# A change to a kernel

A Trainium2 kernel in raw Bass. Each change is traced through the code before it is run; then its result is given, and at the end why.

## The inputs

From the reference program:

~~~python
D_MODEL = 2048
BATCH = 1
SEQ = 256
DEPTH = 1
POOL_WIDTH = D_MODEL // 2
POOL_WINDOWS = (2, 4, 8, 16)
N_POOL_GROUPS = len(POOL_WINDOWS)
POOL_GROUP = POOL_WIDTH // N_POOL_GROUPS
N_Q_HEADS = 16
N_KV_HEADS = 4
GROUP = N_Q_HEADS // N_KV_HEADS
HEAD_DIM = D_MODEL // N_Q_HEADS
NSA_WIDTH = N_Q_HEADS * HEAD_DIM
KV_WIDTH = N_KV_HEADS * HEAD_DIM
CMP_BLOCK = 32
CMP_STRIDE = 16
CMP_HIDDEN = 2 * HEAD_DIM
SEL_BLOCK = 64
N_SEL = 16
WINDOW = 512
Q_BLOCK = 128
ROPE_THETA = 10000.0
EPS = 1e-6
NEG = -1e30
FORCE = 1e6
N_BRANCHES = 2
IN_SPLITS = (POOL_WIDTH, POOL_WIDTH, NSA_WIDTH, KV_WIDTH, KV_WIDTH, KV_WIDTH, KV_WIDTH,
             KV_WIDTH, KV_WIDTH, NSA_WIDTH, 3 * N_Q_HEADS)
D_IN = sum(IN_SPLITS)
CHUNK = 64
N_MEM = 256
N_BRANCH = 3
D_CONV = D_MODEL // 2
CONV_WIDTH = 31
ATTN_HEAD_DIM = 64
D_ATTN = D_MODEL // 2
N_ATTN_HEADS = D_ATTN // ATTN_HEAD_DIM
LEFT_CHUNKS = 8
BAND = LEFT_CHUNKS + 1
MAX_REL = 256
N_MEM_HEADS = 4
D_MEM = D_MODEL // 2
def setup_inputs(seed=0):
    out = dict(first_inputs(seed))
    for name, value in second_inputs(seed + 1).items():
        if name != "x":
            out[name + "_2"] = value
    return out
def setup_inputs(seed=0):
    import zlib
    import numpy as np
    out = dict(_drawn_inputs(seed))
    spreads = {}
    factors = {'cmp_pe_k': 8.0,
     'cmp_w1_k': 2.922,
     'cmp_w2_k': 2.794,
     'cmp_pe_v': 6.514,
     'b_merge': 8.0,
     'mem_norm_g_2': 8.0,
     'gate_b_2': 4.125,
     'conv_b_2': 14.578,
     'conv_ln_b_2': 29.385,
     'rel_bias_2': 25.253,
     'ffn_conv_b_2': 11.954,
     'conv_ln_g_2': 8.0,
     'ffn_norm_g_2': 4.615}
    for name, (base, spread) in spreads.items():
        noise = np.random.default_rng([zlib.crc32(name.encode()), seed]).standard_normal(out[name].shape)
        drawn = base * np.exp(spread * noise) if base else spread * noise
        out[name] = __import__('jax').numpy.asarray(drawn.astype(out[name].dtype))
    for name, factor in factors.items():
        out[name] = (out[name] * factor).astype(out[name].dtype)
    return out
~~~

## The kernel

This version passes the check below. Parts that the changes do not touch are left out, as marked.

~~~python
from contextlib import ExitStack
import numpy as np
import concourse.bass as bass
from concourse import mybir
F32 = mybir.dt.float32
F32R = mybir.dt.float32r
ALU = mybir.AluOpType
ACT = mybir.ActivationFunctionType
AX = mybir.AxisListType
P = 128
T = 256
D = 2048
KD = D // P
POOL_WIDTH = 1024
HEADS, KV_HEADS, HEAD_DIM = 16, 4, 128
KV_WIDTH = KV_HEADS * HEAD_DIM
CMP_BLOCK, CMP_STRIDE = 32, 16
N_CMP = (T - CMP_BLOCK) // CMP_STRIDE + 1
N_BLOCKS = KV_HEADS * N_CMP
N_GATES = 3 * HEADS
EPS = 1e-6
NEG = -1e30
D_CONV, CONV_WIDTH = 1024, 31
D_ATTN, A_HEADS, A_DIM, CHUNK, MAX_REL = 1024, 16, 64, 64, 256
N_MEM, M_HEADS, M_DIM = 256, 4, 256
D_FF = 5632
FFN_TAPS = 3
UNIT = 256
TILE_K = 8
WIDE, WIDE_K = 512, 4
C_UPOOL = 0
C_GPOOL = C_UPOOL + POOL_WIDTH
C_Q = C_GPOOL + POOL_WIDTH
C_KC = C_Q + D
C_VC = C_KC + KV_WIDTH
C_KS = C_VC + KV_WIDTH
C_VS = C_KS + KV_WIDTH
C_KW = C_VS + KV_WIDTH
C_VW = C_KW + KV_WIDTH
C_GNSA = C_VW + KV_WIDTH
# ... lines 41 to 46 left out
C2_QM = C2_V + D_ATTN
# ... lines 48 to 68 left out
        at, n = CONST_AT[name]
# ... lines 70 to 101 left out
SIGNALS = """
    w_hi w_lo w_lo_first tile
    h_sq h_ms norm_col h_apply h_hi h_lo
# ... lines 105 to 117 stand in the diff
    d_const0 d_const d_vec d_xin0 d_xin1 d_xin2 d_xin3 d_raw0 d_raw1 d_raw2 d_w2k d_w2v
# ... lines 119 to 121 left out
SLOTS = 3
# ... lines 123 to 127 left out
def two_blocks(nc, A, out):
    with ExitStack() as ctx:
        S = {name: ctx.enter_context(nc.semaphore(name)) for name in SIGNALS.split()}
        KB = 1024
# ... lines 132 to 135 left out
        def at(name, kb, shape, dt=F32):
            names[0] += 1
            size = 4 * int(np.prod(shape[1:]))
            assert kb * KB + size <= ARENA, (name, kb, size)
            return nc.alloc_sbuf_tensor_at(f"{name}_{names[0]}", shape, dt, offset=base + int(kb * KB)).ap()
# ... lines 141 to 146 stand in the diff
        stats = at("stats", 206.25, [P, 128])
# ... lines 148 to 157 left out
        def halves(bank):
            return bank[:, :].rearrange("p (c t) -> p c t", c=2)
        def pair(x, j):
            return x[:, 2 * j:2 * j + 2, :]
        class Split:
            def __init__(self, name, kb_hi, kb_lo, nk, made, n=T, pad=0):
# ... lines 164 to 179 stand in the diff
        x_rows, out_rows = by_rows(A["x_rows"]), by_rows(out)
        x2_dram = nc.dram_tensor("x2_scratch", (P, 2 * D), F32).ap().rearrange("p (o n) -> p o n", o=2)
        wide_cols = lambda c: slice(c * WIDE, (c + 1) * WIDE)
        x_sb = at("x", RC, [P, KD, T])
        x_squares = at("x_squares", RA, [P, KD, T])
        sq = [at("sq", 184 + 2 * i, [P, 2, T]) for i in range(2)]
        sumsq, rstd = at("sumsq", 188, [P, T]), at("rstd", 189, [P, T])
        h = Split("h", RA, RA + 16, KD, lambda k: ("h_lo", k // 2 + 1))
        q1 = at("q", RB, [P, HEADS, T])
        k_sel, k_win = at("k_sel", RB + 16, [P, KV_HEADS, T]), at("k_win", RB + 20, [P, KV_HEADS, T])
# ... lines 190 to 197 stand in the diff
        kc_t = at("kc", 182.25, [P, KV_HEADS, 16])
# ... lines 199 to 201 left out
        w2_sb = [at("w2k", 190, [P, 2, HEAD_DIM]), at("w2v", 191, [P, 2, HEAD_DIM])]
# ... lines 203 to 209 stand in the diff
        pooled = [Split("pooled", 191.375, 193.375, 2, lambda k: ("pooled_lo", 1))]
# ... lines 211 to 219 left out
        x2_scaled = [at("x2_scaled", (168, 180)[i], [P, 2, WIDE]) for i in range(2)]
        mtmp = [at("merge_tmp", 172 + 4 * i, [P, 2, WIDE]) for i in range(2)]
        msq = [*sq, at("mem_normed", 192, [P, 2, T]), at("mem_normed", 199.5 + 264 * 4 / KB, [P, 2, T])]
        mem_sb = at("mem", RC, [P, KD, T])
        mn = Split("mn", RA, RA + 16, KD, lambda k: ("mn_lo", k // 2 + 1))
        x1 = at("x1", RD, [P, 2, D])
        xn = Split("xn", RB, RB + 16, KD, lambda k: ("turned_lo", KD + k + 1))
        k_mem, v_mem = at("k_mem", RC, [P, 8, T]), at("v_mem", RC + 8, [P, 2, D_ATTN])
        glu = at("glu", RD, [P, 8, PAD + T])
        cy = at("conv_y", RA + 24, [P, 8, T])
        yc = Split("yc", RX, RX + 8, 8, lambda k: ("yc_lo", k // 2 + 1))
# ... lines 231 to 241 left out
        qm = at("q_mem", RA + 8, [P, 8, T])
# ... lines 243 to 257 left out
        units, tiles, FIRST, LAST = [], [], {}, {}
        uses = []
        def unit(name, i, w, rows, col, moving, form="channel", n=UNIT):
            nk = (rows[1] - rows[0]) // P
            view = (w.rearrange("p (k n) -> p k n", n=n) if form == "narrow"
                    else w[rows[0]:rows[1], col:col + n].rearrange("(k p) n -> p k n", p=P))
            step = {UNIT: TILE_K, WIDE: WIDE_K}.get(n, nk)
            FIRST[name, i] = len(tiles)
            for a in range(0, nk, step):
                tiles.append((view[:, a:min(a + step, nk), :], len(units), a))
            LAST[name, i] = len(tiles) - 1
            units.append((name, i, moving, form, n, len(uses)))
            uses.extend((len(units) - 1, o) for o in range(2 if n == WIDE or form == "joint" else 1))
        w_in, w_in2, rows = A["w_in"], A["w_in_2"], (0, D)
        w1 = [A["cmp_w1_" + s].rearrange("l d f -> (l d) f") for s in "kv"]
        for s, col in enumerate((C_KC, C_VC)):
# ... lines 274 to 280 stand in the diff
        unit("gates", 0, A["w_gates"], rows, 0, h, "narrow", N_GATES)
# ... lines 282 to 293 stand in the diff
                unit("mix", 3, A["pool_mix"][3], (0, UNIT), 0, pooled[3])
            unit("ya", c, A["w_pool_out"], (0, POOL_WIDTH), c * WIDE, ypool, "token", WIDE)
# ... lines 296 to 308 stand in the diff
            unit("glu_a", j, w_in2, rows, C2_A + j * UNIT, xn)
# ... lines 310 to 314 left out
        for u in range(2):
            unit("v2", u, w_in2, rows, C2_V + u * WIDE, xn, "token", WIDE)
# ... lines 317 to 323 stand in the diff
        for c in range(4):
# ... lines 325 to 332 left out
        before = [("h_ms", 0), ("h_std", 0), ("split", 0), ("h_apply", 0), ("split", 1), ("h_apply", 1), ("split", 2),
                  ("h_apply", 2), ("h_apply", 3)]
        beside = [[] for _ in range(N_TILES)]
        def place(tile, name, i):
            beside[tile].append((name, i))
        for s, t in enumerate((LAST["raw", 1], LAST["cmp", 0])):
# ... lines 339 to 341 left out
            c = LAST["cmp", s]
# ... lines 343 to 348 stand in the diff
            t = LAST["rope", 11] + 4 * hd
# ... lines 350 to 391 left out
        steps = []
# ... lines 393 to 430 left out
        def lo_ready(t):
# ... lines 432 to 437 stand in the diff
            return 2 * n + o + 1 if n < 4 else 8 + 2 * (2 * (n - 4) + o + 1)
        def released(u, o):
            name, i = units[u][:2]
# ... lines 441 to 464 stand in the diff
        def turned(c, j):
# ... lines 466 to 469 left out
        def wide_bank(name, i, o):
            u = units[[u[:2] for u in units].index((name, i))]
            return main[(u[5] + o) % 3], ("tile", tile_done(name, i)) if o else ("half", wide.index((name, i)) + 1)
        block = ctx.enter_context(nc.Block())
# ... lines 474 to 479 stand in the diff
            for j in range(4):
                e.dma_start(x_sb[:, 4 * j:4 * j + 4, :], xT[:, 4 * j:4 * j + 4, :]).then_inc(S[f"d_xin{j}"], 16)
            e.dma_start(vecs, A["vecs"]).then_inc(S["d_vec"], 16)
# ... lines 483 to 495 left out
        def _(e):
            held = {}
            def chunk_there(moving, k):
                name, v = moving.made(k)
                if held.get(name, 0) < v:
                    e.wait_ge(S[name], v)
                    held[name] = v
            def three(dst, first, a, b, c, d):
                e.matmul(dst, a, b, start=first, stop=True, skip_group_check=True)
                e.matmul(dst, a, d, start=False, stop=True, skip_group_check=True)
                return e.matmul(dst, c, b, start=False, stop=True, skip_group_check=True)
            def work(t):
                _, u, a = tiles[t]
                name, i, mv, form, n, use = units[u]
                bank = main[use % 3]
                src, hi, lo = parts_of(t)
                nk = src.shape[1]
# ... lines 513 to 521 left out
# ... lines 522 to 544 stand in the diff
                    bank, tok = main[(use + o) % 3], slice(o * P, (o + 1) * P)
# ... lines 546 to 555 left out
            def joint_work(t, name, i, mv, use, hi, lo, nk, a):
                for o in range(2):
                    bank, cols = main[(use + o) % 3], slice(o * P, (o + 1) * P)
                    if o and a == 0:
                        for sig, v in released(*uses[use - 2]):
# ... lines 561 to 567 stand in the diff
                    elif t == LAST[name, i]:
                        m.then_inc(S["half"], 1)
            def h_ms(_):
# ... lines 571 to 719 left out
            def h2_val(hd):
# ... lines 721 to 726 left out
                else:
                    e.wait_ge(S["turned_lo"], 2 * KD)
# ... lines 729 to 739 stand in the diff
                        x = e.matmul(SA[:, qt * T:(qt + 1) * T], qm[:, 2 * m + i, qt * P:(qt + 1) * P], k_mem[:, 2 * m + i, :],
# ... lines 741 to 752 left out
            def hm_val(m):
                e.wait_ge(S["hm_pt"], m + 1)
# ... lines 755 to 761 stand in the diff
# ... lines 762 to 764 left out
            steps = {"h_ms": h_ms, "hid": hid_turn, "kc_mm": kc_mm, "vc_mm": vc_mm, "gate_turn": gate_turn, "h1_score": h1_score,
# ... lines 766 to 776 left out
            for o in range(2):
                for t in range(N_TILES - SLOTS, N_TILES):
                    _, u, a = tiles[t]
                    name, i, mv, form, n, use = units[u]
                    src, hi, lo = parts_of(t)
# ... lines 782 to 784 left out
        def _(e):
            def split(t):
                src, hi, _ = parts_of(t)
                e.wait_ge(S[f"d_raw{t % SLOTS}"], 16 * (t // SLOTS + 1))
                if t >= SLOTS:
                    e.wait_ge(S["tile"], t - SLOTS + 1)
                e.activation(hi, src, ACT.Copy).then_inc(S["w_hi"], 1)
            def preload_sqrt(_):
# ... lines 793 to 804 stand in the diff
                    e.wait_ge(S[full], count)
                    e.activation(dst[:, o, :], bank[:, :], ACT.Copy).then_inc(S[sig], 1)
            def v_out(i):
                wide_out("v_tok", i, (v_sel, v_win)[i], "v_tok")
# ... lines 809 to 827 stand in the diff
                e.activation(pooled[g].hi, pu, ACT.Copy).then_inc(S["pooled_hi"], 1)
# ... lines 829 to 833 left out
            def gate0_out(c):
                for o in range(2):
                    e.wait_ge(S["g0_add"], 2 * c + o + 1)
                    e.activation(th1[:, o, :], th1[:, o, :], ACT.Tanh, scale=0.5).then_inc(S["g0_tanh"], 1)
            def gate1_out(c):
                for o in range(2):
# ... lines 840 to 851 stand in the diff
                    e.activation(pair(of.hi, 2 * c + b), turned_bank(c, b), ACT.Copy).then_inc(S["turned_hi"], 2)
# ... lines 853 to 857 left out
            def m2_hi(c):
                if c == 0:
# ... lines 860 to 868 stand in the diff
                    e.wait_ge(S["glu_done"], j)
                e.activation(a_buf, z, ACT.Copy, scale=0.5).then_inc(S["a_copy"], 1)
            def g_out(j, z):
# ... lines 872 to 882 left out
            def gt_out(n):
# ... lines 884 to 893 stand in the diff
                    e.wait_ge(S[full], count)
# ... lines 895 to 897 left out
            def ff_taps(n):
                j, which = n // 2, n % 2
                dst = (fv, fg)[which][j % 2]
# ... lines 901 to 904 left out
                for i in range(2):
                    m = e.activation(dst[:, i, :], fz[which][:, i, :], ACT.Identity, bias=vec("ffn_b", k0 + i),
                                     scale=vec("ffn_w", (k0 + i) * FFN_TAPS + 2))
# ... lines 908 to 1200 left out
        def _(e):
            def split(t):
                src, hi, lo = parts_of(t)
                if t < SLOTS:
                    return
                e.wait_ge(S["w_hi"], t + 1)
                e.tensor_tensor(lo, src, hi.bitcast(F32), ALU.subtract).then_inc(S["w_lo"], 1)
# ... lines 1208 to 1214 stand in the diff
                sin = const("sin").unsqueeze(1).broadcast_to([P, 2, T])
# ... lines 1216 to 1242 stand in the diff
                        e.wait_ge(S["up_dve"], n)
                    e.tensor_tensor(dst[:, :, d:], src[:, :, d:], src[:, :, :T - d], ALU.add).then_inc(S["up_dve"], 1)
                    e.tensor_copy(dst[:, :, 0:d], src[:, :, 0:d]).then_inc(S["up_dve"], 1)
                    n += 2
                    src = dst
                rc = const("rcnt")[:, 16 * g:16 * g + 16].unsqueeze(1).broadcast_to([P, 2, 16])
                e.wait_ge(S["up_dve"], n)
                e.tensor_tensor(src[:, :, 0:16], src[:, :, 0:16], rc, ALU.mult).then_inc(S["up_dve"], 1)
                e.scalar_tensor_tensor(pu[:, :, 16:], src[:, :, 16:], 1.0 / w, pu[:, :, 16:], ALU.mult, ALU.subtract).then_inc(S["up_dve"], 1)
                e.wait_ge(S["up_dve"], n + 1)
                e.tensor_tensor(pu[:, :, 0:16], src[:, :, 0:16], pu[:, :, 0:16], ALU.subtract).then_inc(S["up_dve"], 1)
# ... lines 1254 to 1259 stand in the diff
                    k = 2 * g + c
                    e.scalar_tensor_tensor(pp[0][:, c, :], z[:, c, :], vec("pool_scale", k), pgate[:, k, :], ALU.mult,
                                           ALU.mult).then_inc(S["mix_dve"], 1)
# ... lines 1263 to 1272 left out
            def gate1_out(c):
                e.wait_ge(S["d_gate"], 32 * 5)
# ... lines 1275 to 1282 stand in the diff
                e.wait_ge(S["h1_out"], 2 * c + 2)
                e.tensor_tensor(o, o, th, ALU.mult).then_inc(S["gn_dve"], 1)
# ... lines 1285 to 1299 left out
                    e.tensor_tensor(pair(of.lo, 2 * c + b), turned_bank(c, b), v, ALU.subtract).then_inc(S["turned_lo"], 2)
# ... lines 1301 to 1322 left out
                    e.tensor_tensor(th2[:, o, :], wide_full("gt", n, o), th2[:, o, :], ALU.add).then_inc(S["gt_add"], 1)
# ... lines 1324 to 1330 left out
                        e.scalar_tensor_tensor(m, th, 1.0, z, ALU.add, ALU.mult).then_inc(S["y_dve"], 1)
                    else:
                        e.scalar_tensor_tensor(th, th, 1.0, z, ALU.add, ALU.mult).then_inc(S["y_dve"], 1)
                        e.wait_ge(S["y_dve"], y_count(n, o) - 1)
                        e.scalar_tensor_tensor(m, m, 0.5 if br == 1 else 1.0, th, ALU.mult, ALU.add).then_inc(S["y_dve"], 1)
# ... lines 1336 to 1338 left out
                    e.scalar_tensor_tensor(hres[:, o, wide_cols(c)], wide_full("wo", c, o), 0.5, x2r[c % 2][:, o, :], ALU.mult,
                                           ALU.add).then_inc(S["h_done"], 1)
# ... lines 1341 to 1347 left out
                    e.tensor_tensor(fz[n % 2][:, o, :], wide_bank("ff", n, o)[0][:, 0:T], fr[n % 2][:, o, :],
                                    ALU.add).then_inc(S["ff_add"], 1)
# ... lines 1350 to 1373 left out
            def row_rstd_of(n, rows_, squares, before_):
                e.wait_ge(S["row_sq"], squares)
                e.tensor_reduce(row_sum[n][:, rows_], row_sums[n][:, rows_, :], AX.X, ALU.add).then_inc(S["tn_sum"], 1)
                e.wait_ge(S["tn_std"], before_ + 1)
# ... lines 1378 to 1384 stand in the diff
                for j in range(8):
# ... lines 1386 to 1390 left out
                        e.tensor_tensor(pair(x_squares, j), pair(x_sb, j), pair(x_sb, j), ALU.mult).then_inc(S["h_ms"], 1)
                        n += 1
                        e.wait_ge(S["h_ms"], n)
                    e.tensor_tensor(a, a, b, ALU.add).then_inc(S["h_ms"], 1)
                    n += 1
            def h_std(_):
# ... lines 1397 to 1535 left out
                e.tensor_reduce(sumsq, cy.rearrange("p k t -> p t k"), AX.X, ALU.add).then_inc(S["cv_sum"], 1)
# ... lines 1537 to 1541 left out
                    e.scalar_tensor_tensor(v, mean, -1.0 / D_CONV, v, ALU.mult, ALU.add).then_inc(S["cv_center"], 1)
            def cv_sum2(_):
                e.wait_ge(S["cv_sq"], 1)
                e.tensor_reduce(sumsq, glu[:, :, 0:T].rearrange("p k t -> p t k"), AX.X, ALU.add).then_inc(S["cv_sum"], 1)
# ... lines 1546 to 1551 left out
                    e.tensor_tensor(v, v, rstd.unsqueeze(1).broadcast_to([P, 4, T]), ALU.mult).then_inc(S["cv_scale"], 1)
# ... lines 1553 to 1555 left out
                e.scalar_tensor_tensor(v, ln_tmp[j % 2], 1.0, v, ALU.add, ALU.mult).then_inc(S["cv_silu"], 1)
# ... lines 1557 to 1623 left out
            def fn_gain(c):
                if c == 0:
                    e.wait_ge(S["d_gain"], 16 * 5)
                for o in range(2):
# ... lines 1628 to 1634 stand in the diff
# ... lines 1635 to 1654 left out
        def _(e):
# ... lines 1656 to 1676 left out
                    e.tensor_tensor(pair(mn.lo, j), msq[j % 4], pair(mn.hi, j).bitcast(F32), ALU.subtract).then_inc(S["mn_lo"], 1)
# ... lines 1678 to 1688 left out
            def ff_out(n):
# ... lines 1690 to 1693 left out
# ... lines 1694 to 1702 stand in the diff
# ... lines 1703 to 1718 left out
    parts = {
        "norm_w": chunks(layer("norm_w")), "pool_scale": chunks(layer("pool_scale")),
        "pe_k": layer("cmp_pe_k").T, "pe_v": layer("cmp_pe_v").T,
        "mix_norm": chunks(layer("mix_norm_g_2")), "mem_norm": chunks(layer("mem_norm_g_2")),
        "conv_w": taps(layer("conv_w_2")), "conv_b": chunks(layer("conv_b_2")),
        "ln_g": chunks(layer("conv_ln_g_2")), "ln_b": chunks(layer("conv_ln_b_2")),
# ... lines 1725 to 1750 left out
~~~

## The check

Each version is built for the chip and then run in the instruction-level simulator with its race detector on. The run must end, and the outputs must be finite and agree with the reference within bounds. A version can fail by a data race, a semaphore race, a deadlock, NaN or inf, wrong values, a read of memory that it has not written, or a refusal by the build. The simulator fills memory that was never written with NaN and refuses most reads of bytes that still belong to an earlier tile.

## Change 1, to the kernel above

~~~diff
--- before.py
+++ after.py
@@ -105,13 +105,13 @@
     raw rope_swap rope_dve v_tok half kb_add kb_pad kb_hi kb_lo cmp_tanh cmp_rows cmp_turn hid w2_mm kc_sw kc_dve vc
     gate_tanh gate_rows gate_turn gate6
     h1_score h1_mask h1_exp h1_coef h1_p h1_flip h1_pt_act h1_pt_dve h1_val h1_out
-    gp_tanh gp_done up_copy up_dve pooled_hi pooled_lo mix_dve ypool_hi ypool_lo
+    gp_tanh gp_done up_dve pooled_hi pooled_lo mix_dve ypool_hi ypool_lo
     g0_add g0_tanh ya_done g1_add g1_tanh gn_tanh gn_dve o_hi o_lo yb_dve x1_done
     std rstd nm_sq nm_add nm_apply mn_hi mn_lo turn row_sq tn_sum tn_std tn_rstd x2_done x2_scaled turned_hi turned_lo
     mkv a_copy gl_tanh glu_done glu_pad qkv2
-    cv_first cv_tap cv_sum cv_center cv_sq cv_scale cv_gain cv_tanh cv_silu yc_hi yc_lo
+    right joined cv_first cv_tap cv_sum cv_center cv_sq cv_scale cv_gain cv_tanh cv_silu yc_hi yc_lo
     h2_bias h2_score h2_mask h2_exp h2_prob h2_flip h2_pt h2_val h2_out
-    gt_add gt_tanh y_dve qm ao_hi ao_lo
+    gt_add gt_tanh y_dve ao_hi ao_lo
     hm_score hm_max hm_exp hm_prob hm_flip hm_pt hm_val hm_out mo_hi mo_lo
     h_done ff_right ff_add ff_z ff_id ff_tap ff_tanh ff_gate gated_hi gated_lo down
     fn_gain fn_out_dve fn_out_act
@@ -141,6 +141,7 @@
         raw = [at("w_raw", 8 * i, [P, TILE_K * UNIT]) for i in range(SLOTS)]
         w_hi = [at("w_hi", 24 + 8 * i, [P, TILE_K * UNIT], F32R) for i in range(SLOTS)]
         w_lo = [at("w_lo", 48 + 8 * i, [P, TILE_K * UNIT], F32R) for i in range(SLOTS)]
+        w_parts = at("w_parts", 24, [P, 2, SLOTS, TILE_K * UNIT], F32R)
         RB, RA, RC, RD, RX = 72, 104, 136, 152, 168
         vecs = at("vecs", 195.5, [P, NVEC])
         consts = at("consts", 199.5, [P, NCONST])
@@ -164,16 +165,28 @@
                 self.flat_hi = at(name + "_hi", kb_hi, [P, nk * n + pad], F32R)
                 self.flat_lo = at(name + "_lo", kb_lo, [P, nk * n + pad], F32R)
                 self.hi, self.lo = (f[:, 0:nk * n].rearrange("p (k n) -> p k n", n=n) for f in (self.flat_hi, self.flat_lo))
-                self.made = made
+                self.whole = at(name + "_parts", kb_hi, [P, 2, int(kb_lo - kb_hi) * KB // 4], F32R) if kb_lo - kb_hi < 32 else None
+                self.made, self.n = made, n
+            def parts(self, k):
+                return self.whole[:, :, k * self.n:(k + 1) * self.n]
             def counted(self, made):
                 again = Split.__new__(Split)
                 again.flat_hi, again.flat_lo, again.hi, again.lo, again.made = self.flat_hi, self.flat_lo, self.hi, self.lo, made
+                again.whole, again.n = self.whole, self.n
                 return again
+        class Stacked:
+            def __init__(self, name, kb, nk, n, made):
+                self.both = at(name, kb, [P, nk, P], F32R)
+                self.hi, self.lo = self.both[:, :, 0:n], self.both[:, :, 64:64 + n]
+                self.unused = [self.both[:, :, n:64], self.both[:, :, 64 + n:P]]
+                self.made = made
         class Joint:
             def __init__(self, name, kb, nk, made):
                 self.both = at(name, kb, [P, nk, 2 * T], F32R)
                 self.hi, self.lo = self.both[:, :, 0:T], self.both[:, :, T:]
                 self.made = made
+            def parts(self, k):
+                return halves(self.both[:, k, :])
         chunked = lambda ap: ap.rearrange("(k p) t -> p k t", p=P)
         xT, memT = chunked(A["x"]), chunked(A["mem"])
         by_rows = lambda ap: ap.rearrange("(o p) n -> p o n", p=P)
@@ -190,8 +203,7 @@
         v_sel, v_win = at("v_sel", RB + 24, [P, 2, KV_WIDTH]), at("v_win", RB + 28, [P, 2, KV_WIDTH])
         raw_c = [at("kc_raw", RC, [P, KV_HEADS, T]), at("vc_raw", RC + 4, [P, KV_HEADS, T])]
         kb = at("kb", RC + 8, [P, CMP_BLOCK, N_BLOCKS])
-        kbs = [Split("kb", RD, RD + 8, CMP_BLOCK, lambda k: ("kb_lo", min(k + 2, CMP_BLOCK - 1) // 8 + 1), N_BLOCKS, P - N_BLOCKS)]
-        kbs.append(kbs[0].counted(lambda k: ("kb_lo", 5 + min(k + 2, CMP_BLOCK - 1) // 8)))
+        kbs = [Stacked("kb", RD, CMP_BLOCK, N_BLOCKS, lambda k, s=s: ("kb_lo", 4 * s + k // 8 + 1)) for s in range(2)]
         evac_tmp = [at("evac_tmp", 168 + 2 * i, [P, 2, T]) for i in range(2)]
         s_buf = [at("scores", 172 + 3.125 * i, [P, 800]) for i in range(2)]
         pt_buf = at("pT", 178.25, [P, 1024])
@@ -203,7 +215,12 @@
         kc_raw2, kc_sw = at("kc2", 192, [P, KV_HEADS, N_CMP]), at("kcsw", 192.25, [P, KV_HEADS, N_CMP])
         hid_rows = at("hid_rows", 192.5, [N_BLOCKS, T])
         gate_rows = at("gate_rows", 193.5, [N_GATES, T])
+        gate_part = at("gate_part", 172, [N_GATES, T])
         cmp_th = at("cmp_tanh", 194.5, [N_BLOCKS, T])
+        rights = {"rope": at("right", 186, [P, 2, T]), "gpool": at("right", RC + 8, [P, 2, T]), "mk": at("right", RC + 14, [P, 2, T]),
+                  "qm": at("right", RA + 24, [P, 2, T])}
+        rights["upool"], rights["gnsa"] = rights["gpool"], rights["rope"]
+        gn_z = [at("gate_nsa", 190 + 2 * i, [P, 2, T]) for i in range(2)]
         pgate = at("pool_gate", RC, [P, 8, T])
         pu = at("pool_u", 185.375, [P, 2, T])
         pp = [at("pool_sum", 187.375 + 2 * i, [P, 2, T]) for i in range(2)]
@@ -274,7 +291,7 @@
             for u in range(2):
                 unit("raw", 2 * s + u, w_in, rows, col + u * UNIT, h)
         for i in range(4):
-            unit("rope", i, w_in, rows, (C_KS, C_KW)[i // 2] + i % 2 * UNIT, h)
+            unit("rope", i, w_in, rows, (C_KS, C_KW)[i // 2] + i % 2 * UNIT, h, "joint")
         unit("cmp", 0, w1[0], (0, CMP_BLOCK * HEAD_DIM), 0, kbs[0], "blocks")
         for i in range(2):
             unit("v_tok", i, w_in, rows, (C_VS, C_VW)[i], h, "token", WIDE)
@@ -282,12 +299,12 @@
         for u in range(8):
             if u == 1:
                 unit("cmp", 1, w1[1], (0, CMP_BLOCK * HEAD_DIM), 0, kbs[1], "blocks")
-            unit("rope", 4 + u, w_in, rows, C_Q + u * UNIT, h)
+            unit("rope", 4 + u, w_in, rows, C_Q + u * UNIT, h, "joint")
         for j in range(4):
-            unit("gpool", j, w_in, rows, C_GPOOL + j * UNIT, h)
+            unit("gpool", j, w_in, rows, C_GPOOL + j * UNIT, h, "joint")
             if j >= 1:
                 unit("mix", j - 1, A["pool_mix"][j - 1], (0, UNIT), 0, pooled[j - 1])
-            unit("upool", j, w_in, rows, C_UPOOL + j * UNIT, h)
+            unit("upool", j, w_in, rows, C_UPOOL + j * UNIT, h, "joint")
         for c in range(4):
             unit("gate0", c, A["w_merge"], rows, c * WIDE, h, "token", WIDE)
             if c == 0:
@@ -296,13 +313,13 @@
         for c in range(4):
             unit("gate1", c, A["w_merge"], rows, D + c * WIDE, h, "token", WIDE)
         for c in range(8):
-            unit("gnsa", c, w_in, rows, C_GNSA + c * UNIT, h)
+            unit("gnsa", c, w_in, rows, C_GNSA + c * UNIT, h, "joint")
         for c in range(4):
             unit("yb", c, A["w_nsa_out"], rows, c * WIDE, o_split, "token", WIDE)
         for c in range(4):
             unit("wout", c, A["w_out"], rows, c * WIDE, merged, "token", WIDE)
         for u in range(4):
-            unit("mk", u, A["w_mem_kv"], rows, u * UNIT, mn)
+            unit("mk", u, A["w_mem_kv"], rows, u * UNIT, mn, "joint")
         for u in range(2):
             unit("mv", u, A["w_mem_kv"], rows, D_ATTN + u * WIDE, mn, "token", WIDE)
         for j in range(4):
@@ -317,7 +334,7 @@
         for br, (w, moving) in enumerate(((A["w_conv_out"], yc), (A["w_attn_out"], ao), (A["w_mem_out"], mo))):
             if br == 1:
                 for u in range(4):
-                    unit("qm", u, w_in2, rows, C2_QM + u * UNIT, xn)
+                    unit("qm", u, w_in2, rows, C2_QM + u * UNIT, xn, "joint")
             for c in range(4):
                 unit("gt", 4 * br + c, w_in2, rows, C2_GATES + br * D + c * WIDE, xn, "token", WIDE)
                 unit("y", 4 * br + c, w, (0, 1024), c * WIDE, moving, "token", WIDE)
@@ -343,6 +360,8 @@
             place(c + 1, "hid", s)
             place(c + 2, "kc_mm" if s == 0 else "vc_mm", 0)
             place(c + 3, "kc" if s == 0 else "vc", 0)
+        for i in range(12):
+            place(LAST["rope", i] + 1, "rope_turn", i)
         place(LAST["gates", 0] + 1, "gate_turn", 0)
         place(LAST["gates", 0] + 2, "gate_place", 0)
         for hd in range(HEADS):
@@ -432,6 +451,9 @@
             return ("w_lo_first", t + 1) if t < SLOTS else ("w_lo", t - SLOTS + 1)
         def tile_done(name, i):
             return LAST[name, i] + 1
+        SUMS = [u[:2] for u in units if u[3] in ("joint", "blocks", "narrow") and u[0] != "ff"]
+        def joined(name, i):
+            return 2 * SUMS.index((name, i)) + 2
         def up_base(g):
             return sum(2 * (f + 1) + 3 for f in range(g))
         def y_count(n, o=1):
@@ -441,24 +463,21 @@
             if name == "v_tok":
                 return [("v_tok", 2 * i + o + 1)]
             if name == "mv":
-                return [("mkv", 2 * i + o + 5)]
+                return [("mkv", 2 * i + o + 1)]
             if name == "v2":
                 return [("qkv2", 2 * i + o + 9)]
             if name in ("ff", "wout", "wo", "down", "gate0", "ya", "gate1", "gt"):
                 return [({"ff": "ff_add", "wout": "x1_done", "wo": "h_done", "down": "down", "gate0": "g0_add", "ya": "ya_done",
                           "gate1": "g1_add", "gt": "gt_add"}[name], 2 * i + o + 1)]
-            if name == "rope":
-                return [("rope_swap", i + 1), ("rope_dve", 3 * i + 1)]
+            if (name, i) in SUMS:
+                return [("joined", joined(name, i) - (2 if name in ("cmp", "gates") else 1) + o)]
             if name == "y":
                 return [("y_dve", y_count(i, o) - (1 if i >= 4 else 0))]
             if name == "yb":
                 return [("yb_dve", 4 * i + 2 * o + 1)]
             return [{
-                "raw": ("raw", i + 1), "cmp": ("cmp_rows", i + 1), "gates": ("gate_tanh", 1),
-                "gpool": ("gp_done", i + 1), "upool": ("up_copy", i + 1), "mix": ("mix_dve", 2 * i + 2),
-                "gnsa": ("gn_dve", 2 * i + 1), "mk": ("mkv", i + 1),
+                "raw": ("raw", i + 1), "mix": ("mix_dve", 2 * i + 2),
                 "glu_a": ("a_copy", i + 1), "glu_g": ("gl_tanh", i + 1), "q2": ("qkv2", i + 1), "k2": ("qkv2", i + 5),
-                "qm": ("qm", i + 1),
             }[name]]
         def bank_of(name, i):
             return main[units[[u[:2] for u in units].index((name, i))][5] % 3], tile_done(name, i)
@@ -474,6 +493,9 @@
         def parts_of(t):
             src = tiles[t][0]
             nk, n = src.shape[1], src.shape[2]
+            if n == N_GATES:
+                both = w_hi[t % SLOTS][:, 0:nk * P].rearrange("p (k n) -> p k n", n=P)
+                return [raw[t % SLOTS][:, 0:nk * n].rearrange("p (k n) -> p k n", n=n), both[:, :, 0:n], both[:, :, 64:64 + n]]
             return [buf[t % SLOTS][:, 0:nk * n].rearrange("p (k n) -> p k n", n=n) for buf in (raw, w_hi, w_lo)]
         @block.sync
         def _(e):
@@ -522,23 +544,24 @@
                 if form == "joint":
                     joint_work(t, name, i, mv, use, hi, lo, nk, a)
                     return
-                for o in range(1 if form in ("blocks", "narrow") else 2):
+                if form in ("blocks", "narrow"):
+                    for kk in range(nk):
+                        k = a + kk
+                        chunk_there(mv, k)
+                        if form == "blocks":
+                            rows_, cols_ = mv.both[:, k, :], w_parts[:, :, t % SLOTS, kk * n:(kk + 1) * n]
+                        else:
+                            rows_, cols_ = w_hi[t % SLOTS][:, kk * P:(kk + 1) * P], mv.parts(k)
+                        m = e.matmul(halves(bank), rows_, cols_, start=k == 0, stop=True, skip_group_check=True)
+                    m.then_inc(S["tile"], 1)
+                    return
+                for o in range(2):
                     for kk in range(nk):
                         k = a + kk
                         first = a == 0 and o == 0 and kk == 0
                         chunk_there(mv, k)
-                        if form == "channel":
-                            cols = slice(o * P, (o + 1) * P)
-                            m = three(bank[:, o * T:(o + 1) * T], first, hi[:, kk, cols], mv.hi[:, k, :], lo[:, kk, cols], mv.lo[:, k, :])
-                        elif form == "token":
-                            tok = slice(o * P, (o + 1) * P)
-                            m = three(bank[:, o * T:o * T + n], first, mv.hi[:, k, tok], hi[:, kk, 0:n], mv.lo[:, k, tok], lo[:, kk, 0:n])
-                        elif form == "blocks":
-                            w = slice(k * N_BLOCKS, k * N_BLOCKS + P)
-                            m = three(bank[:, 0:T], first, mv.flat_hi[:, w], hi[:, kk, :], mv.flat_lo[:, w], lo[:, kk, :])
-                        else:
-                            w = slice(kk * n, kk * n + P)
-                            m = three(bank[:, 0:T], first, w_hi[t % SLOTS][:, w], mv.hi[:, k, :], w_lo[t % SLOTS][:, w], mv.lo[:, k, :])
+                        cols = slice(o * P, (o + 1) * P)
+                        m = three(bank[:, o * T:(o + 1) * T], first, hi[:, kk, cols], mv.hi[:, k, :], lo[:, kk, cols], mv.lo[:, k, :])
                 m.then_inc(S["tile"], 1)
             def wide_work(t, name, i, mv, use, hi, lo, nk, a, both=(0, 1)):
                 for o in both:
@@ -561,7 +584,8 @@
                             e.wait_ge(S[sig], v)
                     for kk in range(nk):
                         chunk_there(mv, a + kk)
-                        e.matmul(bank[:, :], hi[:, kk, cols], mv.both[:, a + kk, :], start=a + kk == 0, stop=True, skip_group_check=True)
+                        e.matmul(halves(bank), hi[:, kk, cols], mv.parts(a + kk), start=a + kk == 0, stop=True, skip_group_check=True)
+                    for kk in range(nk):
                         m = e.matmul(bank[:, T:], lo[:, kk, cols], mv.hi[:, a + kk, :], start=False, stop=True, skip_group_check=True)
                     if o:
                         m.then_inc(S["tile"], 1)
@@ -729,11 +753,11 @@
                 e.matmul(OB[r:r + 64, 0:T], v2[:, 0, c], pt[:, 0:T], start=True, stop=False, skip_group_check=True)
                 e.matmul(OB[r:r + 64, P:T], v2[:, 1, c], pt[:, T:], start=False, stop=True, skip_group_check=True).then_inc(S["h2_val"], 1)
             def hm_score(m):
-                e.wait_ge(S["qm"], m + 1)
+                e.wait_ge(S["joined"], joined("qm", m))
                 if m:
                     e.wait_ge(S["hm_exp"], m)
                 else:
-                    e.wait_ge(S["mkv"], 4)
+                    e.wait_ge(S["joined"], joined("mk", 3))
                     e.wait_ge(S["h2_mask"], 3 * A_HEADS)
                 for qt in range(2):
                     for i in range(2):
@@ -755,7 +779,7 @@
                 if m:
                     e.wait_ge(S["hm_out"], m)
                 else:
-                    e.wait_ge(S["mkv"], 8)
+                    e.wait_ge(S["mkv"], 4)
                     e.wait_ge(S["h2_out"], A_HEADS)
                 for i in range(2):
                     for kt in range(2):
@@ -793,12 +817,24 @@
                 e.activation(stats[:, 120:121], eps, ACT.Sqrt)
             def raw_out(i, z):
                 e.activation(pair(raw_c[i // 2], i % 2), z, ACT.Copy).then_inc(S["raw"], 1)
-            def rope_out(i, z):
-                sw = evac_tmp[i % 2]
+            def right_out(name, i):
+                n = SUMS.index((name, i))
+                for o in range(2):
+                    bank, (full, count) = wide_bank(name, i, o)
+                    e.wait_ge(S[full], count)
+                    if n:
+                        e.wait_ge(S["joined"], 2 * n)
+                    e.copy(rights[name][:, o, :], bank[:, T:]).then_inc(S["right"], 1)
+            def rope_out(i):
+                sw, x = evac_tmp[i % 2], pair((k_sel, k_win)[i // 2], i % 2) if i < 4 else pair(q1, i - 4)
+                if i == 0:
+                    e.wait_ge(S["h_lo"], 8)
+                right_out("rope", i)
                 if i >= 2:
                     e.wait_ge(S["rope_dve"], 3 * (i - 1))
-                e.copy(sw[0:64, :, :], z[64:128, :, :])
-                e.copy(sw[64:128, :, :], z[0:64, :, :]).then_inc(S["rope_swap"], 1)
+                e.wait_ge(S["joined"], joined("rope", i))
+                e.copy(sw[0:64, :, :], x[64:128, :, :])
+                e.copy(sw[64:128, :, :], x[0:64, :, :]).then_inc(S["rope_swap"], 1)
             def wide_out(name, i, dst, sig):
                 for o in range(2):
                     bank, (full, count) = wide_bank(name, i, o)
@@ -809,19 +845,28 @@
             def cmp_out(i, z):
                 if i:
                     e.wait_ge(S["cmp_rows"], i)
-                e.activation(cmp_th, z[0:N_BLOCKS, 0, :], ACT.Tanh, scale=0.5).then_inc(S["cmp_tanh"], 1)
+                    e.wait_ge(S["cmp_turn"], i)
+                e.copy(hid_rows, z[0:N_BLOCKS, 1, :]).then_inc(S["right"], 1)
+                e.copy(cmp_th, z[64:64 + N_BLOCKS, 0, :]).then_inc(S["right"], 1)
+                e.wait_ge(S["joined"], joined("cmp", i))
+                e.activation(cmp_th, hid_rows, ACT.Tanh, scale=0.5).then_inc(S["cmp_tanh"], 1)
             def gates_out(i, z):
-                e.activation(gate_rows, z[0:N_GATES, 0, :], ACT.Tanh, scale=0.5).then_inc(S["gate_tanh"], 1)
-            def gpool_out(j, z):
+                e.copy(gate_rows, z[0:N_GATES, 1, :]).then_inc(S["right"], 1)
+                e.copy(gate_part, z[64:64 + N_GATES, 0, :]).then_inc(S["right"], 1)
+                e.wait_ge(S["joined"], joined("gates", 0))
+                e.activation(gate_rows, gate_rows, ACT.Tanh, scale=0.5).then_inc(S["gate_tanh"], 1)
+            def gpool_out(j):
+                if j == 0:
+                    e.wait_ge(S["kb_lo"], 8)
+                right_out("gpool", j)
                 if j < 2:
                     e.wait_ge(S["rope_dve"], 36)
                 else:
                     e.wait_ge(S["gp_done"], j - 1)
-                e.activation(evac_tmp[j % 2], z, ACT.Tanh, scale=0.5).then_inc(S["gp_tanh"], 1)
-            def upool_out(g, z):
-                if g:
-                    e.wait_ge(S["pooled_lo"], g)
-                e.copy(pu, z).then_inc(S["up_copy"], 1)
+                e.wait_ge(S["joined"], joined("gpool", j))
+                e.activation(evac_tmp[j % 2], pair(pgate, j), ACT.Tanh, scale=0.5).then_inc(S["gp_tanh"], 1)
+            def upool_out(g):
+                right_out("upool", g)
                 e.wait_ge(S["up_dve"], up_base(g + 1))
                 if g:
                     e.wait_ge(S["tile"], tile_done("mix", g - 1))
@@ -840,12 +885,16 @@
                     v = gm1[:, o, wide_cols(c)]
                     e.wait_ge(S["g1_add"], 2 * c + o + 1)
                     e.activation(v, v, ACT.Tanh, scale=0.5).then_inc(S["g1_tanh"], 1)
-            def gnsa_out(c, z):
+            def gnsa_out(c):
+                if c == 0:
+                    e.wait_ge(S["ypool_lo"], 4)
+                right_out("gnsa", c)
                 if c < 2:
                     e.wait_ge(S["ya_done"], 8)
                 else:
                     e.wait_ge(S["gn_dve"], 2 * (c - 1))
-                e.activation(evac_tmp[c % 2], z, ACT.Tanh, scale=0.5).then_inc(S["gn_tanh"], 1)
+                e.wait_ge(S["joined"], joined("gnsa", c))
+                e.activation(evac_tmp[c % 2], gn_z[c % 2], ACT.Tanh, scale=0.5).then_inc(S["gn_tanh"], 1)
             def pair_hi(of, c, group):
                 e.wait_ge(S["turn"], group + 1)
                 for b in range(2):
@@ -860,9 +909,13 @@
                     e.wait_ge(S["mo_lo"], 4)
                     e.wait_ge(S["tile"], tile_done("y", 7))
                 pair_hi(m2_split, c, 8 + c)
-            def mk_out(u, z):
-                e.activation(pair(k_mem, u), z, ACT.Copy).then_inc(S["mkv"], 1)
+            def mk_out(u):
+                if u == 0:
+                    e.wait_ge(S["nm_apply"], 16)
+                right_out("mk", u)
             def mv_out(u):
+                if u == 0:
+                    e.wait_ge(S["joined"], joined("mk", 3))
                 wide_out("mv", u, v_mem[:, :, u * WIDE:(u + 1) * WIDE], "mkv")
             def a_out(j, z):
                 if j:
@@ -884,10 +937,10 @@
                 for o in range(2):
                     e.wait_ge(S["gt_add"], 2 * n + o + 1)
                     e.activation(th2[:, o, :], th2[:, o, :], ACT.Tanh, scale=0.5).then_inc(S["gt_tanh"], 1)
-            def qm_out(u, z):
+            def qm_out(u):
                 if u == 0:
-                    e.wait_ge(S["h2_val"], A_HEADS)
-                e.copy(pair(qm, u), z).then_inc(S["qm"], 1)
+                    e.wait_ge(S["yc_lo"], 4)
+                right_out("qm", u)
             def ff_out(n):
                 for o in range(2):
                     bank, (full, count) = wide_bank("ff", n, o)
@@ -1208,7 +1261,18 @@
             def lo_part(of, j, src, hi_sig, lo_sig, count):
                 e.wait_ge(S[hi_sig], count)
                 e.tensor_tensor(pair(of.lo, j), src, pair(of.hi, j).bitcast(F32), ALU.subtract).then_inc(S[lo_sig], 1)
-            def rope_out(i, z):
+            def join(name, i, dst):
+                for o in range(2):
+                    e.wait_ge(S["right"], joined(name, i) - 1 + o)
+                    e.tensor_tensor(dst[:, o, :], wide_bank(name, i, o)[0][:, 0:T], rights[name][:, o, :], ALU.add).then_inc(S["joined"], 1)
+            def join_rows(name, i, z, dst, low, n):
+                e.wait_ge(S["right"], joined(name, i))
+                e.tensor_tensor(dst, z[0:n, 0, :], dst, ALU.add).then_inc(S["joined"], 1)
+                e.wait_ge(S["joined"], joined(name, i) - 1)
+                e.tensor_tensor(dst, dst, low, ALU.add).then_inc(S["joined"], 1)
+            def rope_out(i):
+                join("rope", i, pair((k_sel, k_win)[i // 2], i % 2) if i < 4 else pair(q1, i - 4))
+            def rope_turn(i):
                 dst = pair((k_sel, k_win)[i // 2], i % 2) if i < 4 else pair(q1, i - 4)
                 sw = evac_tmp[i % 2]
                 cos = const("cos").unsqueeze(1).broadcast_to([P, 2, T])
@@ -1216,27 +1280,31 @@
                 e.wait_ge(S["rope_swap"], i + 1)
                 if i == 0:
                     e.wait_ge(S["d_const"], 16)
-                e.tensor_tensor(dst, z, cos, ALU.mult).then_inc(S["rope_dve"], 1)
+                e.tensor_tensor(dst, dst, cos, ALU.mult).then_inc(S["rope_dve"], 1)
                 e.tensor_tensor(sw, sw, sin, ALU.mult).then_inc(S["rope_dve"], 1)
                 e.wait_ge(S["rope_dve"], 3 * i + 2)
                 e.tensor_tensor(dst, dst, sw, ALU.add).then_inc(S["rope_dve"], 1)
             def cmp_out(i, z):
+                join_rows("cmp", i, z, hid_rows, cmp_th, N_BLOCKS)
                 e.wait_ge(S["cmp_tanh"], i + 1)
-                if i:
-                    e.wait_ge(S["cmp_turn"], 1)
-                e.scalar_tensor_tensor(hid_rows, cmp_th, 1.0, z[0:N_BLOCKS, 0, :], ALU.add, ALU.mult).then_inc(S["cmp_rows"], 1)
+                e.scalar_tensor_tensor(hid_rows, cmp_th, 1.0, hid_rows, ALU.add, ALU.mult).then_inc(S["cmp_rows"], 1)
             def gates_out(i, z):
+                join_rows("gates", i, z, gate_rows, gate_part, N_GATES)
                 e.wait_ge(S["gate_tanh"], 1)
                 e.tensor_scalar(gate_rows, gate_rows, 0.5, 0.5, ALU.mult, ALU.add).then_inc(S["gate_rows"], 1)
-            def gpool_out(j, z):
-                e.wait_ge(S["gp_tanh"], j + 1)
+            def gpool_out(j):
                 if j == 0:
                     e.wait_ge(S["kb_add"], 2 * CMP_BLOCK)
-                e.scalar_tensor_tensor(pair(pgate, j), evac_tmp[j % 2], 1.0, z, ALU.add, ALU.mult).then_inc(S["gp_done"], 1)
-            def upool_out(g, z):
+                join("gpool", j, pair(pgate, j))
+                e.wait_ge(S["gp_tanh"], j + 1)
+                e.scalar_tensor_tensor(pair(pgate, j), evac_tmp[j % 2], 1.0, pair(pgate, j), ALU.add, ALU.mult).then_inc(S["gp_done"], 1)
+            def upool_out(g):
                 w, n = 2 << g, up_base(g)
                 src = pu
-                e.wait_ge(S["up_copy"], g + 1)
+                if g:
+                    e.wait_ge(S["pooled_lo"], g)
+                join("upool", g, pu)
+                e.wait_ge(S["joined"], joined("upool", g))
                 for i in range(g + 1):
                     d, dst = 1 << i, pp[i % 2]
                     if i:
@@ -1254,6 +1322,14 @@
                 e.wait_ge(S["up_dve"], n + 3)
                 e.wait_ge(S["pooled_hi"], g + 1)
                 e.tensor_tensor(pooled[g].lo, pu, pooled[g].hi.bitcast(F32), ALU.subtract).then_inc(S["pooled_lo"], 1)
+            def mk_out(u):
+                if u == 0:
+                    e.wait_ge(S["nm_apply"], 16)
+                join("mk", u, pair(k_mem, u))
+            def qm_out(u):
+                if u == 0:
+                    e.wait_ge(S["h2_val"], A_HEADS)
+                join("qm", u, pair(qm, u))
             def mix_out(g, z):
                 e.wait_ge(S["tile"], tile_done("mix", g))
                 for c in range(2):
@@ -1275,8 +1351,14 @@
                 for o in range(2):
                     v = gm1[:, o, wide_cols(c)]
                     e.tensor_tensor(v, wide_full("gate1", c, o), v, ALU.add).then_inc(S["g1_add"], 1)
-            def gnsa_out(c, z):
-                th, o = evac_tmp[c % 2], pair(q1, c)
+            def gnsa_out(c):
+                th, z, o = evac_tmp[c % 2], gn_z[c % 2], pair(q1, c)
+                if c == 0:
+                    e.wait_ge(S["tile"], tile_done("mix", 3))
+                    e.wait_ge(S["ypool_lo"], 4)
+                if c >= 2:
+                    e.wait_ge(S["gn_dve"], 2 * (c - 1))
+                join("gnsa", c, z)
                 e.wait_ge(S["gn_tanh"], c + 1)
                 e.scalar_tensor_tensor(th, th, 1.0, z, ALU.add, ALU.mult).then_inc(S["gn_dve"], 1)
                 e.wait_ge(S["gn_dve"], 2 * c + 1)
@@ -1378,7 +1460,7 @@
                 e.reciprocal(row_rstd[n][:, rows_], row_std[n][:, rows_]).then_inc(S["tn_rstd"], 1)
             evac = {"rope": rope_out, "cmp": cmp_out, "gates": gates_out, "gpool": gpool_out, "upool": upool_out, "mix": mix_out,
                     "gate0": gate0_out, "ya": ya_out, "gate1": gate1_out, "gnsa": gnsa_out, "yb": yb_out, "wout": wout_out,
-                    "glu_g": g_out, "gt": gt_out, "y": y_out, "wo": wo_out,
+                    "glu_g": g_out, "gt": gt_out, "y": y_out, "wo": wo_out, "mk": mk_out, "qm": qm_out,
                     "ff": ff_out, "down": down_out}
             def h_ms(_):
                 n = 0
@@ -1628,7 +1710,7 @@
                     v = hres[:, o, wide_cols(c)]
                     e.wait_ge(S["row_sq"], 24 + 2 * c + o + 1)
                     e.tensor_tensor(v, v, gain_2[c], ALU.mult).then_inc(S["fn_gain"], 1)
-            steps = {"split": split, "h_ms": h_ms, "h_std": h_std, "h_apply": h_apply, "kb_split": kb_split, "kc": kc,
+            steps = {"split": split, "h_ms": h_ms, "h_std": h_std, "h_apply": h_apply, "kb_split": kb_split, "kc": kc, "rope_turn": rope_turn,
                      "gate_place": gate_place, "h1_mask": h1_mask, "h1_coef": h1_coef, "h1_pt": h1_pt, "o_split": o_lo, "nm_ms": nm_ms,
                      "nm_std": nm_std, "nm_apply": nm_apply, "cv_taps": cv_taps, "cv_sum": cv_sum, "cv_center": cv_center,
                      "cv_sum2": cv_sum2, "cv_std": cv_std, "cv_silu": cv_silu, "cv_silu2": cv_silu2, "h2_score": h2_mask,
@@ -1694,9 +1776,8 @@
                 e.tensor_tensor(z, z, rstd.unsqueeze(1).broadcast_to([P, 2, T]), ALU.mult).then_inc(S["ff_z"], 1)
             steps = {"split": split, "kb_add": kb_add, "h1_coef": h1_coef, "mn_split": nm_apply, "glu_pad": glu_pad,
                      "h2_bias": h2_bias}
-            pad_from = CMP_BLOCK * N_BLOCKS
-            e.memset(kbs[0].flat_hi[:, pad_from:].bitcast(F32), 0.0).then_inc(S["kb_pad"], 1)
-            e.memset(kbs[0].flat_lo[:, pad_from:].bitcast(F32), 0.0).then_inc(S["kb_pad"], 1)
+            for v in kbs[0].unused:
+                e.memset(v.bitcast(F32), 0.0).then_inc(S["kb_pad"], 1)
             for name, i in before:
                 if name in steps:
                     steps[name](i)
~~~

### Trace

1. Hunks in order.
- SIGNALS: drops `up_copy` and `qm`, adds `right` and `joined`.
- `w_parts` aliases `w_hi` and `w_lo`. `Split.whole` and `parts` view hi and lo together. `Stacked` replaces the kb split at RD.
- New buffers: `gate_part` (172), `rights` (186, RC+8, RC+14, RA+24), `gn_z` (190, 192).
- rope, gpool, upool, gnsa, mk and qm become "joint", with two bank uses each.
- `rope_turn` is placed one tile after each rope unit.
- `released` now uses `joined`, and the mkv counts shrink.
- `parts_of` packs gates into `w_hi`. PE work for blocks, narrow and joint is rewritten.
- ACT copies right parts, DVE joins them, and the rope, cmp, gates, pool, gnsa, mk and qm evacuations follow.
- The GpSimd pad memsets target `unused`.

2. Aliases. `w_parts` is [P,2,3,2048] at 24 KiB. Part 0 covers 24..48 and part 1 covers 48..72, which are exactly `w_hi` and `w_lo`. `h` lies at 104 and 120, so `whole` is [P,2,4096] and `parts(15)` is columns 3840..4095, inside it. `pooled` gets 2 x 512 floats, 191.375..195.375. Kb is 32·128·4 = 16 KiB at 152..168. Some Split objects are built on lines left out, so their offsets cannot be checked.

3. Joint arithmetic. The first matmul gives half 0 = hi·hi and half 1 = hi·lo, 512 columns, one bank. `start` is true only at chunk 0, so it clears the bits once. The second loop adds lo·hi into `bank[:, T:]`, whose bits are set. The sum of the halves is the three-product result. `Joint.parts` yields the same [P,2,256] shape for ff.

4. Blocks. The stationary operand has kb hi in columns 0..59 and lo in 64..123. Columns 60..63 and 124..127 come from two memsets, so `kb_pad` still reaches 2. Output rows 0..59 hold hi·hi and hi·lo; rows 64..123 half 0 hold lo·hi. ACT copies `z[0:60,1]` and `z[64:124,0]`, and DVE adds `z[0:60,0]` and then `cmp_th`. All three products are present once. The chunk wait is `4*s + k//8 + 1`, at most 8.

5. Gates. nk·P = 16·128 = 2048 floats, exactly one slot. Columns 48..63 and 112..127 keep an earlier tile's finite values and feed only unused output rows. DVE writes lo after `w_hi` t+1, and ACT wrote that slot only after tile t-3. The next ACT write waits for this tile. No uninitialised read appears.

6. Counting. With unit index n in SUMS, `joined` is 2n+2. ACT increments `right` twice per unit. `join` waits for 2n+1 and 2n+2 and increments `joined` to the same values. `right_out` waits for `joined` 2n before overwriting a shared right buffer, so the previous unit's DVE read is over. DVE reads the bank only after ACT's copy of it, so the two engines never meet in one bank; ACT may be in bank o=1 while DVE is in o=0.

7. Release of joint units: `joined - 1 + o` is 2n+1 for o=0 and 2n+2 for o=1, the value after each read. For cmp and gates it is `joined - 2 + 0` = 2n, reached before `join_rows` reads z (its read makes 2n+1). Can PE overwrite the bank early? Cmp 1's bank is at use u. Rope 5 takes u+1 and u+2 in two tiles, and rope 6 returns to it at tile LAST+3. But `hid` 1 stands at LAST+1 on the PE queue and consumes `hid_rows`, which is complete only at `cmp_rows` 2, after both bank readers. Cmp 0's bank returns at v_tok 1, tile LAST+5, also behind its `hid`. For gates, rope 4 fills two tiles and cmp 1 starts at LAST+3, while `gate_turn` at LAST+1 needs `gate_rows`. The release value is too weak alone, yet these data waits cover it. The bodies of `hid_turn` and `gate_turn` are left out; their operands require those waits.

8. Rope. Does ACT deadlock against DVE? ACT copies both rights, then waits for `rope_dve` 3(i-1). For i=2 that is 3, from `rope_turn` 0 at LAST[rope 0]+1; rope 2's evacuation is later. For i=11 it is 30, from turn 9. ACT then waits for `joined(rope, i)`, which DVE supplies in its own evacuation. `rope_turn` i waits for `rope_swap` i+1. `x` is read by ACT before DVE rewrites `dst`. Gpool 0 needs 36, from turn 11 at LAST+1, ahead of gpool's last tile. The tile at which PE first waits for roped data is on lines left out; a later finish by one tile is a residual risk for `h1_score`.

9. Space in time. The rope right at 186..188 overlaps `sq[1]`; `h_lo` 8 closes it. `rights` for the pool at 144 overlaps kb, and `kb_lo` 8 closes that; pgate over `raw_c` waits for `kb_add` 64. `pu` at 185.375 overlaps the rope right, but ACT raises `rope_swap` 12 only after `joined(rope, 11)`, and `rope_turn` 11 waits for it on DVE before `pu` is written. `gn_z` at 190..194 overlaps pp and pooled; `ypool_lo` 4 and tile_done mix 3 close both. Reuse of `gn_z[c%2]` waits for `gn_dve` 2(c-1). The mk right at 150..152 overlaps `v_mem`; `mv_out` waits for joined mk 3. The qm right at 128 overlaps `cy`; `yc_lo` 4 is waited for. `gate_part` at 172 precedes the scores.

10. Pool, mk, qm. `upool` DVE waits for `pooled_lo` g before refilling `pu`, and `joined` before reading it. Its `up_dve` increments remain 2(g+1)+3. Whether `nm_apply` reaches 16 is not shown; 16 chunks in mem make it plausible. `mkv` now counts only mv, 4 increments, matching `hm_val` and `2*i+o+1`. Qm on DVE waits for `h2_val` 16 as ACT did in the earlier text; score waits for `joined("qm", m)`.

11. Cmp rows. For i=1 ACT waits for `cmp_rows` 1 and `cmp_turn` 1 before touching `cmp_th` and `hid_rows`. Tanh waits for both adds, and DVE waits for `cmp_tanh` before multiplying in place. `join_rows` takes one PSUM input per instruction, which is legal on VectorE.

12. Weighing. No certain fault is met. The riskiest new access is the next matmul into a cmp or gates bank, since `released` gives 2n; it is ordered by `place(c + 1, "hid", s)` and `place(LAST["gates", 0] + 1, "gate_turn", 0)`. Remaining risks are hidden placements (deadlock) and hidden buffers overlapping the new ones (race). The forecast is a pass, with a data race as the main alternative.

Verdict before the run: it passes the check (chance of passing: 71 in 100).

### Result

The version read memory that it had not written, or went out of bounds.

~~~text
RuntimeError: Attempt to read data for sbuf tensor h_parts_22_70 (id: 28) accessed memory that's potentially conflicting with
  - h_hi_20_68 (line 140, 
~~~

## Trying a fix

The message names `h_parts_22_70` (id 28) as the tensor read and `h_hi_20_68` as one it conflicts with; it is cut after `(line 140, `. In `Split`, hi, lo and `_parts` are allocated in turn, hence 20 and 22. `h` is written through `h.hi` and `h.lo`, but `parts` reads `self.whole`, a third tensor over 104..136 KiB that nobody writes. Channel units still read `h.hi`; joint `rope` is the first printed reader of `mv.parts(a + kk)`. The simulator keeps the bytes with their writer's tensor, so step 2's equal addresses are not enough. The line `self.whole = at(...)` set it off. `w_parts` makes the same slip over `w_hi` and `w_lo`. Repair needs one tensor per pair, its halves being views. Doing this at the allocations covers every writer and keeps the stacked reads.

~~~diff
--- before.py
+++ after.py
@@ -140,7 +140,6 @@
             return nc.alloc_sbuf_tensor_at(f"{name}_{names[0]}", shape, dt, offset=base + int(kb * KB)).ap()
         raw = [at("w_raw", 8 * i, [P, TILE_K * UNIT]) for i in range(SLOTS)]
-        w_hi = [at("w_hi", 24 + 8 * i, [P, TILE_K * UNIT], F32R) for i in range(SLOTS)]
-        w_lo = [at("w_lo", 48 + 8 * i, [P, TILE_K * UNIT], F32R) for i in range(SLOTS)]
         w_parts = at("w_parts", 24, [P, 2, SLOTS, TILE_K * UNIT], F32R)
+        w_hi, w_lo = ([w_parts[:, part, i, :] for i in range(SLOTS)] for part in range(2))
         RB, RA, RC, RD, RX = 72, 104, 136, 152, 168
         vecs = at("vecs", 195.5, [P, NVEC])
@@ -163,8 +162,12 @@
         class Split:
             def __init__(self, name, kb_hi, kb_lo, nk, made, n=T, pad=0):
-                self.flat_hi = at(name + "_hi", kb_hi, [P, nk * n + pad], F32R)
-                self.flat_lo = at(name + "_lo", kb_lo, [P, nk * n + pad], F32R)
+                width = nk * n + pad
+                self.whole = at(name + "_parts", kb_hi, [P, 2, width], F32R) if (kb_lo - kb_hi) * KB == 4 * width else None
+                if self.whole is None:
+                    self.flat_hi = at(name + "_hi", kb_hi, [P, width], F32R)
+                    self.flat_lo = at(name + "_lo", kb_lo, [P, width], F32R)
+                else:
+                    self.flat_hi, self.flat_lo = self.whole[:, 0, :], self.whole[:, 1, :]
                 self.hi, self.lo = (f[:, 0:nk * n].rearrange("p (k n) -> p k n", n=n) for f in (self.flat_hi, self.flat_lo))
-                self.whole = at(name + "_parts", kb_hi, [P, 2, int(kb_lo - kb_hi) * KB // 4], F32R) if kb_lo - kb_hi < 32 else None
                 self.made, self.n = made, n
             def parts(self, k):
~~~

Writers and readers of `h`, `mn`, `xn` and the weight slots now name one tensor each, at unchanged addresses, so the ownership refusal should end. Splits whose halves are not adjacent stay separate; the printed users of `parts` are adjacent at 16 KiB. No count and no space total changes. Remaining risks are hidden code that depends on separate tensors, and a race or deadlock that this early stop hid, above all around the new `right` and `joined` waits. Chance of passing: 72 in 100.

The patched version read memory that it had not written, or went out of bounds.

~~~text
RuntimeError: Attempt to read data for sbuf tensor kb_24_72 (id: 30) accessed memory that's potentially conflicting with
  - kb_23_71 (line 140, 
~~~

### A second try, on top of the first

The first try mended its fault: `h_parts` is gone from the message, and a second fault that it hid shows. `kb_24_72` (id 30) is the tensor read, `kb_23_71` the one in conflict; the text is cut after `(line 140, `. The names count `at` calls: the list over `range(2)` builds two `Stacked` objects, each allocating `kb` at RD, 23 for `kbs[0]` and 24 for `kbs[1]`. GpSimd clears only `kbs[0].unused`, columns 60..63 and 124..127. Cmp 1 reads all of `mv.both[:, k, :]` through `kbs[1]`, so these columns still belong to the first tensor. The old text shared one Split by `counted`; the list line of the change broke that. Repair needs one tensor with two counts.

~~~diff
--- before.py
+++ after.py
@@ -208,4 +208,5 @@
         kb = at("kb", RC + 8, [P, CMP_BLOCK, N_BLOCKS])
         kbs = [Stacked("kb", RD, CMP_BLOCK, N_BLOCKS, lambda k, s=s: ("kb_lo", 4 * s + k // 8 + 1)) for s in range(2)]
+        kbs[1].both, kbs[1].hi, kbs[1].lo, kbs[1].unused = kbs[0].both, kbs[0].hi, kbs[0].lo, kbs[0].unused
         evac_tmp = [at("evac_tmp", 168 + 2 * i, [P, 2, T]) for i in range(2)]
         s_buf = [at("scores", 172 + 3.125 * i, [P, 800]) for i in range(2)]
~~~

Both cmp units now read the tensor that GpSimd padded and the splits write, so the padding columns stay readable; the second allocation is left without a user. The counts remain 1 to 4 and 5 to 8, and the address is the same. The gates' unused columns already share `w_parts`, and the printed right buffers are written through the name that reads them. What remains is a race, a deadlock or a left-out alias later in the run, which two early stops have kept from view. Chance of passing: 75 in 100.

The patched version passed the check.

The run confirms that one tensor per shared range, for `h` and for both `kbs`, ends the refusals; it ran in the simulator, not on a chip. The `w_parts` hunk had no run of its own. The body of `kb_split`, which fills `kbs`, is left out, so it is not shown whether the padding columns alone were in conflict in the second message. Addresses, waits and instructions are as before, so the patch only quiets the check while the program does the same, and no overlap is given up. A second `kb` allocation is left unused and could be dropped.

## Why change 1 failed

The rule comes from the check and the messages: for most reads, bytes are read through the tensor that wrote them, and an equal address is not enough. Before the change these lines were safe because matmuls sliced `w_hi`, `w_lo`, `flat_hi` and `flat_lo`, the tensors that the producers wrote, and both cmp passes shared one pair of kb handles.

By the code a chip would likely be unharmed: the addresses are fixed, the bytes are identical, and `chunk_there` waits for `h_lo`. No chip run is shown.

The trace in hindsight. Step 2 went wrong. It found that the two parts "are exactly `w_hi` and `w_lo`" and that `parts(15)` of `h` lies "inside it", and took equal bytes for a legal read. It never asked under which tensor those bytes had been written, though the check refuses most reads of bytes that belong to an earlier tile and `at` makes a new named tensor at each call.

Step 4 erred the same way. It credited two memsets with the pad columns without asking whether both passes read the tensor that they cleared.

Step 5 ended with "No uninitialised read appears" after checking the `w_hi` side. The gates matmul also reads `mv.parts(k)`, a slice of the unwritten `whole` of `h`.

Step 12 therefore ranked the wrong access. The release in step 7 was not judged a fault: the patched version passes with it unchanged.

To carry over. When a change adds a second fixed-address tensor over existing buffers, for a combined view or a second pass, check that every byte read through it was written through that very tensor; for most reads, matching offsets do not satisfy this simulator.
